# A change to a kernel

A Trainium2 kernel in raw Bass. Each change is traced through the code before it is run; then its result is given, and at the end why.

## The inputs

From the reference program:

~~~python
D_MODEL = 1024
BATCH = 1
SEQ = 256
DEPTH = 2
HEAD_DIM = 64
ROPE_THETA = 10000.0
NORM_EPS = 1e-6
NEG_INF = -1e30
D_FF = 4 * D_MODEL
Q_BLOCK = 128
MAX_POS_OFFSET = 4096
MLA_HEADS = 8
MLA_Q_RANK = 384
MLA_KV_RANK = 256
MLA_NOPE = 64
MLA_ROPE = 32
MLA_V = 64
DIL_CONFIGS = ((128, 1), (512, 4), (2048, 16))
DIL_GROUPS = len(DIL_CONFIGS)
DIL_HEADS = 4
DIFF_HEADS = 4
DIFF_DIM = 64
MOBA_HEADS = 8
MOBA_BLOCK = 256
MOBA_TOPK = 3
MOBA_Q_CHUNK = 32
N_EVEN = (DEPTH + 1) // 2
N_ODD = DEPTH // 2
EVEN_IN = MLA_Q_RANK + MLA_KV_RANK + MLA_ROPE + 3 * DIL_GROUPS * DIL_HEADS * HEAD_DIM
EVEN_OUT = MLA_HEADS * MLA_V + DIL_HEADS * HEAD_DIM
ODD_IN = 3 * DIFF_HEADS * 2 * DIFF_DIM + 3 * MOBA_HEADS * HEAD_DIM
ODD_OUT = DIFF_HEADS * 2 * DIFF_DIM + MOBA_HEADS * HEAD_DIM
DEPTH_2 = 1
GRID_W = 64
CTX_LEN = 256
MIX_WIDTH = D_MODEL // 2
GQA_HEADS = MIX_WIDTH // HEAD_DIM
GQA_KV_HEADS = GQA_HEADS // 4
NA_HEADS = MIX_WIDTH // HEAD_DIM
NA_WIN_ROWS = 8
N_BRANCHES = 4
def setup_inputs(seed=0):
    out = dict(first_inputs(seed))
    for name, value in second_inputs(seed + 1).items():
        if name != "x":
            out[name + "_2"] = value
    return out
def setup_inputs(seed=0):
    import zlib
    import numpy as np
    out = dict(_drawn_inputs(seed))
    spreads = {}
    factors = {'mla_q_lat_norm': 8.0,
     'mla_kv_lat_norm': 5.971,
     'mla_q_norm': 6.568,
     'mla_k_norm': 5.599,
     'dil_q_norm': 8.0,
     'dil_k_norm': 8.0,
     'diff_q_norm': 4.539,
     'diff_k_norm': 8.0,
     'diff_subln': 3.087,
     'moba_q_norm': 8.0,
     'moba_k_norm': 8.0,
     'norm1_g_2': 8.0,
     'q_norm_g_2': 8.0,
     'k_norm_g_2': 8.0,
     'na_rpb_2': 64.0,
     'conv_b_2': 64.0,
     'conv_norm_g_2': 62.477,
     'final_norm_g_2': 8.284,
     'norm2_g_2': 8.0,
     'router_bias_2': 4.167}
    for name, (base, spread) in spreads.items():
        noise = np.random.default_rng([zlib.crc32(name.encode()), seed]).standard_normal(out[name].shape)
        drawn = base * np.exp(spread * noise) if base else spread * noise
        out[name] = __import__('jax').numpy.asarray(drawn.astype(out[name].dtype))
    for name, factor in factors.items():
        out[name] = (out[name] * factor).astype(out[name].dtype)
    return out
~~~

## The kernel

This version passes the check below. Parts that the changes do not touch are left out, as marked.

~~~python
from contextlib import ExitStack
import numpy as np
import concourse.bass as bass
from concourse import mybir
F32 = mybir.dt.float32
I32 = mybir.dt.int32
R32 = mybir.dt.float32r
ALU = mybir.AluOpType
ACT = mybir.ActivationFunctionType
AX = mybir.AxisListType.X
P = 128
D = 1024
SEQ = 256
KT = D // P
TT = SEQ // P
W = 512
FF = 4 * D
HD = 64
EPS = 1e-6
NEG = -1e30
QR, KVR, NOPE, ROPE, MH = 384, 256, 64, 32, 8
QKD = NOPE + ROPE
DIL = ((128, 1), (512, 4), (2048, 16))
DG, DH = 3, 4
E_IN = QR + KVR + ROPE + 3 * DG * DH * HD
E_OUT = MH * HD + DH * HD
O_IN = 6 * 512
NEXP, EFF = 16, 512
GATE0 = 3840
TAPS = 31
PADT = SEQ + TAPS - 1
LAM_INIT = 0.8 - 0.6 * float(np.exp(-0.3))
RING = 4
SLOT = KT * W
NST = 8
TWO_PI = 2.0 * float(np.pi)
PI_LO = 3.1415925
CONSTS = (("ident", 128), ("c0", 128), ("c1", 256), ("d0", 384), ("d1", 768), ("na", 512), ("ax", 128),
          ("invf", 48), ("tri", 16))
DFT = (("CL", 512), ("SL", 512), ("CD", 128), ("SD", 128))
COLS = (("c", 24), ("adab", 144), ("nmix", 16), ("nmlp", 16), ("n1", 8), ("n2", 8), ("qlat", 3), ("kvlat", 2),
        ("subln", 1), ("convw", 124), ("convb", 4), ("convg", 4))
ROWS = (("mlaq", 96), ("mlak", 96), ("dilq", 64), ("dilk", 64), ("diffq", 64), ("diffk", 64), ("mobaq", 64),
        ("mobak", 64), ("gqaq", 64), ("gqak", 64), ("lam", 256), ("rbias", 16))
def offsets(parts):
    at, out = 0, {}
    for name, n in parts:
        out[name] = (at, at + n)
        at += n
    return out, at
def shape_constants():
# ... lines 52 to 69 left out
    out["invf"] = np.tile(np.concatenate([f, f32_])[None], (P, 1))
    out["tri"] = np.tile((np.arange(4)[None, :] < np.arange(4)[:, None]).astype(np.float32).reshape(1, 16), (P, 1))
# ... lines 72 to 79 left out
def weight_stream(t):
    S = []
    def add(name, src, k, n):
        S.append((name, src.rearrange("(k p) n -> p k n", p=P), k, n))
    def mod(l, j):
        w = t["ada_w"][l] if l < 2 else t["w_mod_2"][0]
        add(("mod", l, j), w[:, j * W:(j + 1) * W], KT, W)
    for j in range(4):
        mod(0, j)
    for i in range(6):
        n = min(W, E_IN - i * W)
        add(("ein", i), t["even_w_in"][0][:, i * W:i * W + n], KT, n)
        mod(0, 4 + i)
    mod(0, 10)
    mod(0, 11)
    add(("uq",), t["mla_w_uq"][0].rearrange("r h d -> r (h d)"), 3, 768)
    add(("ukv",), t["mla_w_ukv"][0].rearrange("r h d -> r (h d)"), 2, 1024)
    for n in range(2):
        add(("eout", n), t["even_w_out"][0][:, n * W:(n + 1) * W], 6, W)
    def mlp(l):
        for j in range(FF // W):
            add(("w1", l, j), t["mlp_w1"][l][:, j * W:(j + 1) * W], KT, W)
            for m in mod_in_mlp(j):
                mod(l + 1, m)
            add(("w2", l, j), t["mlp_w2"][l][j * W:(j + 1) * W, :], 4, D)
    mlp(0)
    for i in range(6):
        add(("oin", i), t["odd_w_in"][0][:, i * W:(i + 1) * W], KT, W)
    for n in range(2):
        add(("oout", n), t["odd_w_out"][0][:, n * W:(n + 1) * W], KT, W)
    mlp(1)
    for i, (a, n) in enumerate(IN2):
        add(("in2", i), t["w_in_2"][0][:, a:a + n], KT, n)
    for b in range(4):
        add(("gate", 2 * b), t["w_in_2"][0][:, GATE0 + 2 * b * W:GATE0 + (2 * b + 1) * W], KT, W)
        add(("branch", b), t["w_branch_2"][0, b], 4, D)
        add(("gate", 2 * b + 1), t["w_in_2"][0][:, GATE0 + (2 * b + 1) * W:GATE0 + (2 * b + 2) * W], KT, W)
    for n in range(2):
        add(("out2", n), t["w_out_2"][0][:, n * W:(n + 1) * W], KT, W)
    return S
def mod_in_mlp(j):
    return (j,) if j < 4 else (2 * j - 4, 2 * j - 3)
IN2 = ((0, 512), (512, 256), (768, 512), (1280, 512), (1792, 512), (2304, 512), (2816, 512), (3328, 512))
CTX_AT = {1: 0, 3: 256, 4: 768}
MODSEQ = [(0, j) for j in range(12)] + [(1, j) for j in range(12)]
for _j in range(12):
    MODSEQ += [(2, _j)] + ([(3, _j)] if _j < 4 else [])
def spread(ap, dim, n):
    ap = ap.unsqueeze(dim)
    shape = list(ap.shape)
    shape[dim] = n
    return ap.broadcast_to(shape)
def units():
    out = []
    for ph, heads in (("dil", DH), ("mla", MH), ("diff", 4), ("moba", 8), ("gqa", 8), ("na", 8)):
        out += [(ph, h, t) for h in range(heads) for t in range(TT)]
    return out
def program(nc, t, out):
    stream = weight_stream(t)
    number = {s[0]: n for n, s in enumerate(stream)}
    NSTREAM = len(stream)
    CO, NCO = offsets(CONSTS)
    CC, NCC = offsets(COLS)
    CR, NCR = offsets(ROWS)
    UNITS = units()
    ctx = ExitStack()
    with ctx:
        def sb(name, n, dt=F32):
            return ctx.enter_context(nc.sbuf_tensor(name, [P, n], dt))
        sems = {}
        def S(name):
            if name not in sems:
                sems[name] = ctx.enter_context(nc.semaphore(name))
            return sems[name]
# ... lines 154 to 157 left out
        X = sb("X", TT * D)[:, :].rearrange("p (t n) -> p t n", t=TT)
# ... lines 159 to 161 left out
        U = sb("U", 6144)
        AUX = sb("AUX", 4608)
        QK = sb("QK", 4608)
        def at(name, first, n):
            return nc.alloc_sbuf_tensor_at(name, [P, n], R32, offset=arena + 4 * first)
        WH = at("WH", 0, 4096)[:, :].rearrange("p (s n) -> p s n", s=4)
        WL = at("WL", 4096, 4096)[:, :].rearrange("p (s n) -> p s n", s=4)
        HH = at("HH", 8192, 1024)[:, :].rearrange("p (k n) -> p k n", k=4)
        HL = at("HL", 9216, 1024)[:, :].rearrange("p (k n) -> p k n", k=4)
        XH = at("XH", 10240, 2048)[:, :].rearrange("p (k n) -> p k n", k=KT)
        XL = at("XL", 12288, 2048)[:, :].rearrange("p (k n) -> p k n", k=KT)
        OTb = sb("OT", KT * SEQ)
        OT = OTb[:, :].rearrange("p (k n) -> p k n", k=KT)
        G = sb("G", 4 * D)[:, :].rearrange("p (s n) -> p s n", s=4)
# ... lines 176 to 178 left out
        acc = scratch[:, 0:2 * W].rearrange("p (s n) -> p s n", s=2)
        tmp = scratch[:, 2 * W:4 * W].rearrange("p (s n) -> p s n", s=2)
        nab = scratch[:, :].rearrange("p (s t n) -> p s t n", s=2, t=2)
        ones = sb("ones", P)
        zero = sb("zero", 1)
        cond = sb("cond", 24)
# ... lines 185 to 198 left out
        ps = ctx.enter_context(nc.psum_tensor("ps", [P, 8, W], F32))
        DF, NDFT = offsets(DFT)
# ... lines 201 to 224 left out
        YF = AUX[:, 0:1024].rearrange("p (k n) -> p k n", k=4)
        Z = YF
        YC = AUX[:, 1024:2048].rearrange("p (k n) -> p k n", k=4)
# ... lines 228 to 231 left out
        def chunk(name):
            n = number[name]
            _, _, k, w = stream[n]
            s = n % RING
            return ring[:, s * SLOT:s * SLOT + k * w].rearrange("p (k n) -> p k n", k=k)
        def arrived(eng, name):
            n = number[name]
            eng.wait_ge(S(f"loaded{n % RING}"), 16 * (n // RING + 1))
            return chunk(name)
# ... lines 241 to 257 left out
        def last_in(s):
            return stream[max(range(s, NSTREAM, RING))][0]
        def quarter(w, i):
            return w[:, :, i * P:(i + 1) * P] if w.shape[1] == KT else w[:, i:i + 1, :]
        def split_slot(cu, k):
            return [w[:, cu % 4, :].rearrange("p (k n) -> p k n", k=k) for w in (WH, WL)]
        def expert_unit(e, j, i):
            c, q = (i % 2, i // 2) if i < 8 else (2, i - 8)
            m = 3 * j + c
            s, k = m % RING, KT if c < 2 else 4
            w = ring[:, s * SLOT:(s + 1) * SLOT].rearrange("p (k n) -> p k n", k=k)
            return s, 16 * (loads_of[s] + m // RING + 1) + e * 12, quarter(w, q), KT if c < 2 else 1
        def qkt(off, tiles):
            return QK[:, off:off + tiles * SEQ].rearrange("p (k n) -> p k n", k=tiles)
        mlaQ, mlaK = qkt(0, 8), qkt(2048, 8)
        dilQ, dilK = qkt(0, 6), qkt(1536, 6)
        diffQ, diffK, mobaQ, mobaK = qkt(0, 4), qkt(1024, 4), qkt(2048, 4), qkt(3072, 4)
        gqaQ, gqaK, gqaC = qkt(0, 4), qkt(1024, 1), qkt(1280, 1)
        naQ, naK, naC = qkt(1536, 4), qkt(2560, 4), qkt(3584, 4)
        def half(ap, h, a, n):
            return ap[64 * (h % 2):64 * (h % 2) + 64, h // 2, a:a + n]
        def scores_of(u):
# ... lines 280 to 296 left out
        def softmax_of(u):
            ph, h, t = u
            nk = P * (t + 1)
            if ph == "dil":
                return [(0, DG * nk, con(f"d{t}"))]
            if ph == "diff":
                return [(m * nk, nk, con(f"c{t}")) for m in range(2)]
            if ph in ("mla", "moba"):
                return [(0, nk, con(f"c{t}"))]
            if ph == "gqa":
                return [(0, 2 * SEQ, zero[:, :].broadcast_to([P, W]))]
            return [(0, 2 * SEQ, nab[:, h % 2, t, :])]
# ... lines 309 to 326 left out
        def blocks_of(u):
            return sum(len(v) for _, v in values_of(u))
# ... lines 329 to 331 left out
        def output_of(u):
            ph, h, t = u
            if ph == "diff":
                return OkO[:, t, h * P:(h + 1) * P]
            ok = {"mla": OkE, "dil": OkE, "moba": OkO, "gqa": OkB, "na": OkB}[ph]
            c = (0 if ph in ("mla", "gqa") else 512) + h * HD
            return ok[:, t, c:c + HD]
        def wide(u):
            return u[0] == "dil"
        def pt_bank(i):
            b = 4 if wide(UNITS[i]) else 4 + i % 2
            return ps[:, b:b + 2, :].rearrange("p b n -> p (b n)") if wide(UNITS[i]) else ps[:, b, :]
        def s_bank(i):
            return ps[:, 2 * (i % 2):2 * (i % 2) + 2, :].rearrange("p b n -> p (b n)")
        def span(ph):
            ids = [i for i, u in enumerate(UNITS) if u[0] == ph]
            return ids[0], ids[-1] + 1
# ... lines 349 to 373 left out
        TRPH = ("dil", "mla", "otE", "odd", "otO", "b2", "otB")
        tr0 = {}
        at = 0
        for ph in TRPH:
# ... lines 378 to 404 left out
        HPH = ("dilq", "dilk", "mla", "odd0", "odd1", "odd3", "odd4", "gq", "gk")
        hc0 = {}
        at = 0
        for ph in HPH:
            hc0[ph] = at
            at += len(head_calls(ph))
        def calls_until(ph):
            return hc0[ph] + len(head_calls(ph))
# ... lines 413 to 428 left out
        for ph in ("ein", "lat", "oin", "in2"):
            g0[ph] = at
            at += len(groups(ph))
        def small_loads():
            return [(X, t["x"][0].rearrange("(t p) n -> p t n", p=P)), (consts[:, :], t["consts"]), (cols[:, :], t["cols"]),
                    (rows[:, :], t["rows"].partition_broadcast(P)), (posi[:, :], t["positions"]),
                    (wrt[:, :].rearrange("p (k n) -> p k n", k=KT), t["w_router_2"].rearrange("(k p) n -> p k n", p=P))]
        NSMALL = len(small_loads())
        RES = ("eout", "mlp0", "oout", "mlp1", "out2")
        NORMS = ("mix0", "mlp0", "mix1", "mlp1", "mix2", "ctx2", "mlp2")
# ... lines 439 to 467 left out
        def _(pe):
            mm = nc.tensor.matmul
            pe.wait_ge(S("consts_in"), 16 * NSMALL)
            pe.wait_ge(S("ones_set"), 2)
            def mm3(o, lh, ll, rh, rl, start, stop):
                mm(o, lh, rh, start=start, stop=False)
                mm(o, lh, rl, start=False, stop=False)
                return mm(o, ll, rh, start=False, stop=stop)
            def mod_sum(q):
                pe.wait_ge(S("mod_acc"), q + 1)
                if q:
                    pe.wait_ge(S("mod_fin"), q)
                mm(ps[:, 6, :], ones[:, :], acc[:, q % 2, :], start=True, stop=True).then_inc(S("mod_sum"), 1)
            def norm_transposes(i):
                pe.wait_ge(S("norm_scaled"), 2 * (i + 1))
                for k in range(KT):
                    n = KT * i + k
                    if n >= 4 and k % 2 == 0:
                        pe.wait_ge(S("norm_out"), n - 2)
                    for tt in range(TT):
                        last = nc.tensor.transpose(ps[:, 4 + (k // 2) % 2, 256 * (k % 2) + P * tt:256 * (k % 2) + P * tt + P],
                                                   xs[:, tt, k * P:(k + 1) * P], ident)
                    last.then_inc(S("norm_tr"), 1)
# ... lines 491 to 503 left out
            def head_transposes(ph, j0=0, j1=None):
                for j, (src, dst) in list(enumerate(tr_list(ph)))[j0:j1]:
                    n = tr0[ph] + j
                    if n >= 4 and n % 2 == 0:
                        pe.wait_ge(S("qkt_out"), n - 2)
                    for tt in range(TT):
                        s = src(tt)
                        d = s.shape[-1]
                        last = nc.tensor.transpose(ps[0:d, 4 + (n // 2) % 2, 256 * (n % 2) + P * tt:256 * (n % 2) + P * tt + P],
                                                   s, ident)
                    last.then_inc(S("qkt"), 1)
            def attention(ph):
                a, b = span(ph)
                def score(i):
                    if i >= 2:
                        pe.wait_ge(S("masked"), i - 1)
                    for c, q, k, n in scores_of(UNITS[i]):
                        last = mm(s_bank(i)[:, c:c + n], q, k, start=True, stop=True)
                    last.then_inc(S("scored"), 1)
                def transposes(i):
                    pe.wait_ge(S("exped"), i + 1)
                    lag = 1 if wide(UNITS[i]) else 2
                    if i >= lag:
                        pe.wait_ge(S("pt_out"), i - lag + 1)
                    for j in range(blocks_of(UNITS[i])):
                        last = nc.tensor.transpose(pt_bank(i)[:, j * P:(j + 1) * P], Eb[:, i % 3, j * P:(j + 1) * P], ident)
                    last.then_inc(S("pt"), 1)
                def weigh(i):
                    pe.wait_ge(S("pt_out"), i + 1)
                    if i >= 2:
                        pe.wait_ge(S("o_out"), i - 1)
                    n = 0
                    for (c0, c1), vs in values_of(UNITS[i]):
                        for j, v in enumerate(vs):
                            last = mm(ps[:, 6 + i % 2, c0:c1], PTb[:, i % 2, n * P:(n + 1) * P], v,
                                      start=(j == 0), stop=(j == len(vs) - 1))
                            n += 1
                    last.then_inc(S("weighed"), 1)
                for i in range(a, b + 3):
                    if i < b:
                        score(i)
                    if a <= i - 2 < b:
                        transposes(i - 2)
                    if a <= i - 3:
                        weigh(i - 3)
            def out_projection(name, nk, r):
                for n in range(2):
                    wt = arrived(pe, (name, n))
                    for tt in range(TT):
                        for k in range(nk):
                            last = mm(ps[:, 2 * n + tt, :], (M2 if name == "out2" else OT)[:, k, P * tt:P * tt + P],
                                      wt[:, k, :], start=(k == 0), stop=(k == nk - 1))
                        last.then_inc(S("res"), 1)
            def mlp(l, q0, r):
                qd = [q0]
                for j in range(FF // W):
                    for f in range(4):
                        cu, n = 64 * l + 8 * j + f, 32 * l + 4 * j + f
                        wh, wl = split_slot(cu, KT)
                        pe.wait_ge(S("lo_done"), cu + 1)
                        if n >= 2:
                            pe.wait_ge(S("hid_read"), 3 * (n - 1))
                        for k in range(KT):
                            last = mm3(ps[:, 4 + n % 2, 0:SEQ], wh[:, k, :], wl[:, k, :], XH[:, k, :], XL[:, k, :],
                                       start=(k == 0), stop=(k == KT - 1))
                        last.then_inc(S("hid"), 1)
                    for k in range(4):
                        cu = 64 * l + 8 * j + 4 + k
                        wh, wl = split_slot(cu, 1)
                        pe.wait_ge(S("lo_done"), cu + 1)
                        pe.wait_ge(S("hid_out"), 32 * l + 4 * j + k + 1)
                        for n in range(2):
                            for tt in range(TT):
                                c, cn = slice(P * tt, P * tt + P), slice(n * W, (n + 1) * W)
                                last = mm3(ps[:, 2 * n + tt, :], HH[:, k, c], HL[:, k, c], wh[:, 0, cn], wl[:, 0, cn],
                                           start=(j == 0 and k == 0), stop=(j == 7 and k == 3))
                                if j == 7 and k == 3:
                                    last.then_inc(S("res"), 1)
                        if not (j == 7 and k == 3):
                            last.then_inc(S("w2_used"), 1)
                    for m in mod_in_mlp(j):
                        mod_sum(qd[0])
                        qd[0] += 1
                        if l == 1 and m < 4:
                            mod_sum(qd[0])
                            qd[0] += 1
            for q in range(4):
                mod_sum(q)
            norm_transposes(0)
            pe.wait_ge(S("norm_out"), KT)
            projections("ein", after=lambda name: mod_sum(4 + name[1]) if name[0] == "ein" else None)
            pe.wait_ge(S("lat_scaled"), 1)
            for k in range(5):
# ... lines 597 to 607 left out
            head_transposes("dil")
            pe.wait_ge(S("qkt_out"), tr0["mla"])
            pe.wait_ge(S("proj_out"), g0["oin"])
            pe.wait_ge(S("mod_fin"), 12)
            attention("dil")
            pe.wait_ge(S("roped"), calls_until("mla"))
            head_transposes("mla")
            pe.wait_ge(S("qkt_out"), tr0["otE"])
            attention("mla")
            pe.wait_ge(S("o_out"), span("mla")[1])
            head_transposes("otE")
            pe.wait_ge(S("qkt_out"), tr0["odd"])
            out_projection("eout", 6, 0)
            norm_transposes(1)
            pe.wait_ge(S("split_x"), 1)
            mlp(0, 12, 1)
            norm_transposes(2)
            pe.wait_ge(S("norm_out"), 3 * KT)
            def after_odd(name):
                if name[1] == 4:
                    pe.wait_ge(S("roped"), calls_until("odd1"))
                    head_transposes("odd", 0, 8)
            projections("oin", after_odd)
            pe.wait_ge(S("qkt_out"), tr0["odd"] + 8)
            pe.wait_ge(S("proj_out"), g0["in2"])
            attention("diff")
            pe.wait_ge(S("roped"), calls_until("odd4"))
            head_transposes("odd", 8, 16)
            pe.wait_ge(S("qkt_out"), tr0["otO"])
            attention("moba")
            pe.wait_ge(S("sub_done"), 1)
            pe.wait_ge(S("o_out"), span("moba")[1])
            head_transposes("otO")
            pe.wait_ge(S("qkt_out"), tr0["b2"])
            out_projection("oout", 8, 2)
            norm_transposes(3)
            pe.wait_ge(S("split_x"), 2)
            mlp(1, 24, 3)
            norm_transposes(4)
            norm_transposes(5)
            pe.wait_ge(S("norm_out"), 6 * KT)
            def after_b2(name):
                if name[1] == 3:
                    pe.wait_ge(S("roped"), calls_until("gk"))
                    head_transposes("b2", 0, 6)
                if name[1] == 5:
                    head_transposes("b2", 6, None)
# ... lines 655 to 673 left out
            CL = dft("CL").rearrange("p (t n) -> p t n", t=2)
            SL = dft("SL").rearrange("p (t n) -> p t n", t=2)
# ... lines 676 to 681 left out
            for g in range(4):
                pe.wait_ge(S("dft1_out"), g + 1)
                b, c = 4 + g // 2, SEQ * (g % 2)
                mm(ps[:, b, c:c + SEQ], dft("CD"), Z12[:, g, 0:SEQ], start=True, stop=False)
                mm(ps[:, b, c:c + SEQ], dft("SD"), Z12[:, g, SEQ:2 * SEQ], start=False, stop=True).then_inc(S("dft2"), 1)
            pe.wait_ge(S("dft2_out"), 4)
            pe.wait_ge(S("conv_sq"), 1)
# ... lines 689 to 755 left out
        def _(act):
            A = nc.scalar.activation
            for dst, src in small_loads():
                act.dma_start(dst, src).then_inc(S("consts_in"), 16)
            act.wait_ge(S("consts_in"), 16 * NSMALL)
            A(cond[:, :], col("c"), ACT.Silu).then_inc(S("cond"), 1)
            act.wait_ge(S("angles"), 2)
            A(rope[:, 0:192], rope[:, 0:192], ACT.Sin).then_inc(S("sines"), 1)
            A(lam[:, 2:4], lam[:, 0:2], ACT.Exp).then_inc(S("lam_exp"), 1)
            def square_sums(i, src):
                for tt in range(TT):
                    A(xs[:, tt, :], src[:, tt, :], ACT.Square, accum_out=ss[:, 2 * (i % 2) + tt:2 * (i % 2) + tt + 1]) \
                        .then_inc(S("norm_sq"), 1)
            def norm_out(i, dst):
                l, v = ((0, 0), (0, 3), (1, 0), (1, 3), (2, 0), (3, 0), (2, 3))[i]
                act.wait_ge(S("coef"), i + 1)
                for k in range(KT):
                    act.wait_ge(S("norm_tr"), KT * i + (k | 1) + 1)
                    p = ps[:, 4 + (k // 2) % 2, 256 * (k % 2):256 * (k % 2) + 256]
                    ins = A(dst[:, k, :], p, ACT.Identity, bias=modc[:, l, v, k:k + 1], scale=coef[:, i, k:k + 1])
                    if i in (1, 3, 6):
                        ins = A(XH[:, k, :], p, ACT.Identity, bias=modc[:, l, v, k:k + 1], scale=coef[:, i, k:k + 1])
                    ins.then_inc(S("norm_out"), 1)
            def proj_out(ph, place, only=None):
                for j, (name, _, nk, tt, c, w) in enumerate(groups(ph)):
                    if only is not None and name[1] not in only:
                        continue
                    g = g0[ph] + j
                    act.wait_ge(S("proj"), g + 1)
                    cps = place(j, name, tt, c, w, ps[:, g % 4, 0:w])
                    for dst, src, *scale in cps:
                        last = A(dst, src, ACT.Copy, scale=scale[0] if scale else 1.0)
                    last.then_inc(S("proj_out"), 1)
            def qkt_out(ph, j0=0, j1=None):
                for j, (src, dst) in list(enumerate(tr_list(ph)))[j0:j1]:
                    n = tr0[ph] + j
                    act.wait_ge(S("qkt"), (n | 1) + 1)
                    d = dst.shape[0]
                    gain = col("subln")[:, 0:1] if ph == "otO" and j < 4 else 1.0
                    A(dst, ps[0:d, 4 + (n // 2) % 2, 256 * (n % 2):256 * (n % 2) + 256], ACT.Copy, scale=gain) \
                        .then_inc(S("qkt_out"), 1)
            def head_squares(ph, projected):
                act.wait_ge(S("proj_out"), projected)
                for n, (x, *_) in enumerate(head_calls(ph)):
                    c = hc0[ph] + n
                    if c >= 2:
                        act.wait_ge(S("heads_summed"), c - 1)
                    h, d = x.shape[1], x.shape[2]
                    A(sqb[:, c % 2, 0:h * d].rearrange("p (h d) -> p h d", h=h), x, ACT.Square).then_inc(S("heads_sq"), 1)
            def attention(ph):
                a, b = span(ph)
                for i in range(a, b + 2):
                    if i < b:
                        act.wait_ge(S("masked"), i + 1)
                        for j, (c, n, _) in enumerate(softmax_of(UNITS[i])):
                            last = A(Eb[:, i % 3, c:c + n], Eb[:, i % 3, c:c + n], ACT.Exp, bias=mx[:, i % NST, j:j + 1],
                                     scale=-1.0, accum_out=sm[:, i % NST, j:j + 1])
                        last.then_inc(S("exped"), 1)
                    if i - 2 >= a:
                        m = i - 2
                        n = P * blocks_of(UNITS[m])
                        act.wait_ge(S("pt"), m + 1)
                        if m >= 2:
                            act.wait_ge(S("weighed"), m - 1)
                        A(PTb[:, m % 2, 0:n], pt_bank(m)[:, 0:n], ACT.Copy).then_inc(S("pt_out"), 1)
            def mlp_hi(l, u):
                j, i = u // 8, u % 8
                cu = 64 * l + u
                w = arrived(act, ("w1", l, j) if i < 4 else ("w2", l, j))
                if u >= 4:
                    if i < 4:
                        act.wait_ge(S("w2_used"), 31 * l + 4 * (j - 1) + i + 1)
                    else:
                        act.wait_ge(S("hid"), 32 * l + 4 * j + i - 4 + 1)
                A(split_slot(cu, KT if i < 4 else 1)[0], quarter(w, i % 4), ACT.Copy).then_inc(S("hi_done"), 1)
            def mlp(l):
                for n in range(32):
                    m = 32 * l + n
                    act.wait_ge(S("hid"), m + 1)
                    if m >= 2:
                        act.wait_ge(S("hid_out"), m - 1)
                    r, sq = tmp[:, m % 2, 0:SEQ], tmp[:, m % 2, SEQ:2 * SEQ]
                    A(r, ps[:, 4 + m % 2, 0:SEQ], ACT.Relu).then_inc(S("hid_read"), 1)
                    act.wait_ge(S("hid_read"), 3 * m + 1)
                    A(HH[:, n % 4, :], r, ACT.Square).then_inc(S("hid_read"), 1)
                    A(sq, r, ACT.Square).then_inc(S("hid_read"), 1)
                    mlp_hi(l, 8 * (n // 4) + 4 + n % 4)
                    if n % 4 == 3 and n < 31:
                        for f in range(4):
                            mlp_hi(l, 8 * (n // 4 + 1) + f)
# ... lines 846 to 859 left out
            for k in range(5):
                act.wait_ge(S("lat_tr"), min((k | 1) + 1, 5))
                gain = col("qlat")[:, k:k + 1] if k < 3 else col("kvlat")[:, k - 3:k - 2]
                A(cT[:, k, :], ps[:, 4 + (k // 2) % 2, 256 * (k % 2):256 * (k % 2) + 256], ACT.Copy, scale=gain) \
                    .then_inc(S("lat_out"), 1)
            def lat_place(j, name, tt, c, w, p):
                if name[0] == "uq":
                    return [(AUX[:, 768 * tt + c:768 * tt + c + w], p)]
                h0 = c // P
                v = p.rearrange("p (h d) -> p h d", d=P)
                return [(Km[:, tt, h0:h0 + 4, 0:NOPE], v[:, :, 0:NOPE]), (Vm[:, tt, h0:h0 + 4, :], v[:, :, NOPE:])]
# ... lines 871 to 910 left out
            def in2_place(j, name, tt, c, w, p):
                i = name[1]
                seen = [g for g in groups("in2")[:j] if g[0] == name]
                if len(seen) >= 2:
                    return [(Uc[:, tt, CTX_AT[i]:CTX_AT[i] + w], p)]
                dst = U2[:, tt, IN2[i][0]:IN2[i][0] + w]
                if i == 0:
                    return [(dst.rearrange("p (j g d) -> p g j d", g=2, d=HD), p.rearrange("p (g j d) -> p g j d", g=2, d=HD))]
                return [(dst, p, HD ** -0.5) if i == 2 else (dst, p)]
# ... lines 920 to 953 left out
            def expert_hi(e, j, i):
                s, load, w, k = expert_unit(e, j, i)
                act.wait_ge(S(f"loaded{s}"), load)
                if i < 3:
                    act.wait_ge(S("w2_used"), 62 + 3 * j - 2 + i + e * 3)
                elif i == 3:
                    act.wait_ge(S("res"), 20 + 4 * j + e * 4)
                elif i % 2 == 0:
                    act.wait_ge(S("gate_used"), 4 * j + (i - 4) // 2 + 1 + e * 4)
                else:
                    act.wait_ge(S("merge"), 32 + 4 * j + (i - 4) // 2 + 1 + e * 4)
                A(split_slot(i, k)[0], w, ACT.Copy).then_inc(S("hi_done"), 1)
# ... lines 966 to 970 left out
            def expert(e, j, last=False):
                def silu(f):
                    act.wait_ge(S("merge"), 32 + 4 * j + f + 1 + e * 4)
                    act.wait_ge(S("merge_out"), 32 + 4 * j + f - 1 + e * 4)
                    A(tmp[:, f % 2, 0:SEQ], ps[:, 4 + f % 2, 0:SEQ], ACT.Silu).then_inc(S("merge_act"), 1)
                for f in range(4):
                    expert_hi(e, j, 4 + 2 * f)
                    expert_hi(e, j, 5 + 2 * f)
                    silu(f)
                if not last:
                    for i in range(4):
                        expert_hi(e, j + 1, i)
# ... lines 983 to 990 left out
        def _(pool):
            pool.memset(ones[:, :], 1.0).then_inc(S("ones_set"), 1)
            pool.memset(zero[:, :], 0.0).then_inc(S("ones_set"), 1)
            pool.wait_ge(S("consts_in"), 16 * NSMALL)
            def gate_bias(l):
                for i, v in enumerate((2, 5)):
                    b = (t["ada_b"][l] if l < 2 else t["b_mod_2"][0])[v * D:(v + 1) * D]
                    pool.dma_start(G[:, 2 * (l % 2) + i, :], b.partition_broadcast(P)) \
                        .then_inc(S(f"gate_bias{l}"), 16)
            links = [0]
            def link(ins):
                links[0] += 1
                ins.then_inc(S("pool_chain"), 1)
                pool.wait_ge(S("pool_chain"), links[0])
            def rotate(ph):
                for n, (x, _, _, cos, sin, r0, pairs) in enumerate(head_calls(ph)):
# ... lines 1007 to 1027 left out
                    pool.wait_ge(S("roped"), hc0[ph] + n + 1)
            def mlp(l):
                for j in range(FF // W):
                    for i in range(8):
                        cu = 64 * l + 8 * j + i
                        hi, lo = split_slot(cu, KT if i < 4 else 1)
                        src = quarter(chunk(("w1", l, j) if i < 4 else ("w2", l, j)), i % 4)
                        pool.wait_ge(S("hi_done"), cu + 1)
                        pool.tensor_tensor(out=lo, in0=src, in1=hi.bitcast(F32), op=ALU.subtract).then_inc(S("lo_done"), 1)
            def expert(e, j):
                for i in range(12):
                    _, _, src, k = expert_unit(e, j, i)
                    hi, lo = split_slot(i, k)
                    pool.wait_ge(S("hi_done"), 128 + 12 * j + i + 1 + e * 12)
                    pool.tensor_tensor(out=lo, in0=src, in1=hi.bitcast(F32), op=ALU.subtract).then_inc(S("lo_done"), 1)
            def na_bias(h):
                if h >= 2:
                    pool.wait_ge(S("masked"), span("na")[0] + 2 * (h - 1))
                pool.dma_start(nab[:, h % 2, :, 0:256], t["na_bias"][h].rearrange("(t p) n -> p t n", p=P)) \
                    .then_inc(S("nab_in"), 16)
            def na_mask(h):
                pool.wait_ge(S("nab_in"), 16 * (h + 1))
                pool.tensor_tensor(out=nab[:, h % 2, :, 0:256], in0=nab[:, h % 2, :, 0:256],
                                   in1=con("na").rearrange("p (t n) -> p t n", t=2), op=ALU.add).then_inc(S("nab"), 1)
# ... lines 1052 to 1080 left out
        def _(dve):
            V = nc.vector
            chain = [0]
            def link(ins):
                chain[0] += 1
                ins.then_inc(S("dve_chain"), 1)
                dve.wait_ge(S("dve_chain"), chain[0])
            def ts(o, i, a, b=None, p=ALU.mult, q=ALU.add):
                if b is None:
                    return V.tensor_scalar(o, i, a, None, p)
                return V.tensor_scalar(o, i, a, b, p, q)
            def tt_(o, a, b, op=ALU.mult):
                return V.tensor_tensor(o, a, b, op)
            def stt(o, a, s, b, p=ALU.mult, q=ALU.add):
                return V.scalar_tensor_tensor(out=o, in0=a, scalar=s, in1=b, op0=p, op1=q)
            def rstd(y, x, inv_n, scale=None):
                n = x.shape[-1]
                v, xh = (wn[:, i, 0:n] for i in range(2))
                link(ts(v, x, inv_n, EPS))
                ts(xh, v, -0.5)
                link(ts(y.bitcast(I32), v.bitcast(I32), -0.5, 1597463007.0))
                for _ in range(3):
                    link(tt_(v, y, y))
                    link(tt_(v, v, xh))
                    link(stt(y, v, 1.5, y, ALU.add, ALU.mult))
                if scale is not None:
                    link(ts(y, y, scale))
            def norm_heads(ph):
                for n, (x, gain, scale, *_) in enumerate(head_calls(ph)):
                    c = hc0[ph] + n
                    h, d = x.shape[1], x.shape[2]
                    dve.wait_ge(S("heads_sq"), c + 1)
                    V.reduce_sum(ss[:, 16:16 + h], sqb[:, c % 2, 0:h * d].rearrange("p (h d) -> p h d", h=h), axis=AX) \
                        .then_inc(S("heads_summed"), 1)
                    dve.wait_ge(S("heads_summed"), c + 1)
                    rstd(wn[:, 2, 0:h], ss[:, 16:16 + h], 1.0 / d, scale)
                    link(tt_(x, x, spread(wn[:, 2, 0:h], 2, d)))
                    tt_(x, x, spread(gain, 1, h)).then_inc(S("heads_scaled"), 1)
            def mod_acc(q):
                l, j = MODSEQ[q]
                name = ("mod", min(l, 2), j)
                w = arrived(dve, name)
                a = acc[:, q % 2, :]
                c0 = 8 * min(l, 3) if l > 1 else 0
                c0 = {0: 0, 1: 0, 2: 8, 3: 16}[l]
                link(ts(a, w[:, 0, :], cond[:, c0:c0 + 1]))
                for k in range(1, KT):
                    ins = stt(a, w[:, k, :], cond[:, c0 + k:c0 + k + 1], a)
                    if k < KT - 1:
                        link(ins)
                ins.then_inc(S("mod_acc"), 1)
            def mod_fin(q):
                l, j = MODSEQ[q]
                v, hf = j // 2, j % 2
                dve.wait_ge(S("mod_sum"), q + 1)
                p = ps[:, 6, :]
                if v in (2, 5):
                    dve.wait_ge(S(f"gate_bias{l}"), 32)
                    g = G[:, 2 * (l % 2) + v // 3, hf * W:(hf + 1) * W]
                    tt_(g, g, p, ALU.add).then_inc(S("mod_fin"), 1)
                    dve.wait_ge(S("mod_fin"), q + 1)
                    return
                w4 = mtmp.rearrange("p (c n) -> p c n", c=4)
                link(tt_(w4, p.rearrange("p (c n) -> p c n", c=4), spread(ident, 1, 4)))
                m = modc[:, l, v, 4 * hf:4 * hf + 4]
                link(V.reduce_sum(m, w4, axis=AX))
                bias = col("adab")[:, 48 * min(l, 2) + 8 * v + 4 * hf:48 * min(l, 2) + 8 * v + 4 * hf + 4]
                tt_(m, m, bias, ALU.add).then_inc(S("mod_fin"), 1)
                dve.wait_ge(S("mod_fin"), q + 1)
            def norm(i, src):
                l, v = ((0, 1), (0, 4), (1, 1), (1, 4), (2, 1), (3, 1), (2, 4))[i]
                gain = (col("nmix")[:, 0:8], col("nmlp")[:, 0:8], col("nmix")[:, 8:16], col("nmlp")[:, 8:16],
                        col("n1"), col("n1"), col("n2"))[i]
                stt(coef[:, i, :], modc[:, l, v, :], 1.0, gain, ALU.add, ALU.mult).then_inc(S("coef"), 1)
                dve.wait_ge(S("norm_sq"), 2 * i + 2)
                r = ss[:, 4:6]
                rstd(r, ss[:, 2 * (i % 2):2 * (i % 2) + 2], 1.0 / D)
                for tt in range(TT):
                    ts(xs[:, tt, :], src[:, tt, :], r[:, tt:tt + 1]).then_inc(S("norm_scaled"), 1)
            def split_x(i, n):
                for k in range(KT):
                    dve.wait_ge(S("norm_out"), KT * i + k + 1)
                    last = tt_(XL[:, k, :], hT[:, k, :], XH[:, k, :].bitcast(F32), ALU.subtract)
                last.then_inc(S("split_x"), 1)
            def mlp_lo(l, j):
                for f in range(4):
                    n = 32 * l + 4 * j + f
                    dve.wait_ge(S("hid_read"), 3 * n + 3)
                    tt_(HL[:, f, :], tmp[:, n % 2, SEQ:2 * SEQ], HH[:, f, :].bitcast(F32), ALU.subtract) \
                        .then_inc(S("hid_out"), 1)
            def mlp(l, q):
                q0 = q
                for j in range(FF // W):
                    mlp_lo(l, j)
                    for m in mod_in_mlp(j):
                        for _ in range(2 if l == 1 and m < 4 else 1):
                            mod_acc(q)
                            if q > q0:
                                mod_fin(q - 1)
                            q += 1
                mod_fin(q - 1)
            def residual(r, s):
                for n in range(2):
                    for tt in range(TT):
                        m = 2 * n + tt
                        dve.wait_ge(S("res"), 4 * r + m + 1)
                        link(tt_(xs[:, tt, n * W:(n + 1) * W], ps[:, m, :], G[:, s, n * W:(n + 1) * W]))
                        x = X[:, tt, n * W:(n + 1) * W]
                        tt_(x, x, xs[:, tt, n * W:(n + 1) * W], ALU.add).then_inc(S("res_out"), 1)
                dve.wait_ge(S("res_out"), 4 * r + 4)
            def attention(ph, between=None):
                a, b = span(ph)
                for i in range(a, b + 4):
                    if i < b:
                        dve.wait_ge(S("scored"), i + 1)
                        if i >= 3:
                            dve.wait_ge(S("pt"), i - 2)
                        if ph == "na" and i % 2 == 0:
                            dve.wait_ge(S("nab"), (i - a) // 2 + 1)
                        for j, (c, n, mask) in enumerate(softmax_of(UNITS[i])):
                            pc = j * W
                            last = V.tensor_tensor_reduce(out=Eb[:, i % 3, c:c + n], in0=s_bank(i)[:, pc:pc + n], in1=mask[:, 0:n],
                                                          scale=-1.0, scalar=3e38, op0=ALU.add, op1=ALU.min,
                                                          accum_out=mx[:, i % NST, j:j + 1])
                        last.then_inc(S("masked"), 1)
                    if a <= i - 4:
                        m = i - 4
                        dve.wait_ge(S("weighed"), m + 1)
                        o = ps[:, 6 + m % 2, :]
                        n = 2 if ph == "diff" else 1
                        link(V.reciprocal(rc[:, m % NST, 0:n], sm[:, m % NST, 0:n]))
                        if ph == "diff":
                            t2 = wn[:, 2, 0:P]
                            link(stt(t2, o[:, P:2 * P], rc[:, m % NST, 1:2], spread(lam[:, 5], 1, P), ALU.mult, ALU.mult))
                            stt(output_of(UNITS[m]), o[:, 0:P], rc[:, m % NST, 0:1], t2).then_inc(S("o_out"), 1)
                        else:
                            ts(output_of(UNITS[m]), o[:, 0:HD], rc[:, m % NST, 0:1]).then_inc(S("o_out"), 1)
                    if between:
                        between(i)
            def sub_norm():
                dve.wait_ge(S("o_out"), span("diff")[1])
                sq = hTb[:, 0:1024].rearrange("p (t h d) -> p t h d", t=2, h=4)
                o = OkO[:, :, 0:512].rearrange("p t (h d) -> p t h d", h=4)
                for tt in range(TT):
                    last = tt_(sq[:, tt], o[:, tt], o[:, tt])
                link(last)
                link(V.reduce_sum(ss[:, 16:24], hTb[:, 0:1024].rearrange("p (g d) -> p g d", d=P), axis=AX))
                rstd(wn[:, 2, 0:8], ss[:, 16:24], 1.0 / P, 1.0 - LAM_INIT)
                for tt in range(TT):
                    last = tt_(o[:, tt], o[:, tt], spread(wn[:, 2, 4 * tt:4 * tt + 4], 2, P))
                last.then_inc(S("sub_done"), 1)
            cw = col("convw").rearrange("p (c j) -> p c j", c=4)
            TAP_ORDER = [TAPS // 2] + [j for j in range(TAPS) if j != TAPS // 2]
# ... lines 1234 to 1265 left out
            link(tt_(tm, tm, sn, ALU.max))
            ts(cs, tm, -1.0, float(np.pi / 2)).then_inc(S("angles"), 1)
            lv = row("lam").rearrange("p (i d) -> p i d", i=4)
            for i in range(2):
                link(V.tensor_tensor_reduce(out=rw[:, 3, 0:64], in0=lv[:, 2 * i, :], in1=lv[:, 2 * i + 1, :], scale=1.0,
                                            scalar=0.0, op0=ALU.mult, op1=ALU.add, accum_out=lam[:, i:i + 1]))
            V.engine_nop().then_inc(S("angles"), 1)
            dve.wait_ge(S("cond"), 1)
            for q in range(4):
                mod_acc(q)
# ... lines 1276 to 1299 left out
            for q in (7, 8):
                mod_acc(q)
                mod_fin(q - 1)
            norm_heads("dilk")
            for q in (9, 10, 11):
                mod_acc(q)
                mod_fin(q - 1)
            mod_fin(11)
            norm_heads("mla")
            attention("dil")
            attention("mla")
            residual(0, 0)
            norm(1, X)
            split_x(1, 0)
            mlp(0, 12)
            residual(1, 1)
            norm(2, X)
            for c in (0, 1, 3, 4):
                norm_heads(f"odd{c}")
            attention("diff")
            attention("moba", between=lambda i: sub_norm() if i == span("moba")[0] + 4 else None)
            residual(2, 2)
            norm(3, X)
            split_x(3, 1)
            mlp(1, 24)
            residual(3, 3)
            norm(4, X)
            dve.wait_ge(S("ctx_in"), 16)
            dve.wait_ge(S("norm_tr"), 5 * KT)
            norm(5, ctx_x)
            norm_heads("gq")
            norm_heads("gk")
            for f in range(4):
                dve.wait_ge(S("glu_sig"), f + 1)
# ... lines 1334 to 1367 left out
            tri = con("tri").rearrange("p (a b) -> p a b", a=4)
            def ranks(dst, v, n, w1, w2):
                for g in range(n):
                    a = spread(v[:, g, :], 1, 4)
                    b = spread(v[:, g, :], 2, 4)
                    tt_(w1[:, g], a, b, ALU.is_gt)
                    last = tt_(w2[:, g], a, b, ALU.is_equal)
                link(last)
                link(tt_(w2, w2, spread(tri, 1, n)))
                link(tt_(w1, w1, w2, ALU.add))
                link(V.reduce_sum(dst, w1, axis=AX))
# ... lines 1379 to 1396 left out
            with dve.Fori(0, NEXP // 4) as it:
                e = it * 4
                for j in range(4):
# ... lines 1400 to 1407 left out
                    for n in range(2):
                        for tt in range(TT):
# ... lines 1410 to 1413 left out
                            y = accY[:, tt, n * W:(n + 1) * W]
                            stt(y, ps[:, m, :], gt[:, bass.ds(16 * tt + e + j, 1)], y).then_inc(S("res_out"), 1)
            dve.wait_ge(S("res_out"), 20 + 4 * NEXP)
            for tt in range(TT):
# ... lines 1418 to 1423 left out
            for tt in range(TT):
                stt(xs[:, tt, :], X[:, tt, :], ss[:, 4 + tt:5 + tt], G[:, 2, :], ALU.mult, ALU.mult).then_inc(S("final_done"), 1)
def kernel(**inputs):
    import concourse.bacc as _bacc
# ... lines 1428 to 1430 left out
    def col(v):
        return v.reshape(-1, P).T
# ... lines 1433 to 1452 left out
    aps = {n: nc.dram_tensor("in_" + n, v.shape, mybir.dt.from_np(v.dtype), kind="ExternalInput").ap() for n, v in arr.items()}
    out = nc.dram_tensor("out_0", (1, SEQ, D), F32, kind="ExternalOutput").ap()
# ... lines 1455 to 1458 left out
~~~

## The check

Each version is built for the chip and then run in the instruction-level simulator with its race detector on. The run must end, and the outputs must be finite and agree with the reference within bounds. A version can fail by a data race, a semaphore race, a deadlock, NaN or inf, wrong values, a read of memory that it has not written, or a refusal by the build. The simulator fills memory that was never written with NaN and refuses most reads of bytes that still belong to an earlier tile. The race detector takes semaphore waits and drains, with what follows from them, as order. Queue order serves between TensorE's matmuls and transposes, except in the row-tile case below; on another engine it does not order a compute instruction's write after an earlier compute instruction's read, whatever the distance. It also counts as data races, when nothing orders them, two engines on one PSUM bank and 32-partition quadrant, reads included; two matmuls from different row tiles of one tiling mode into one bank and quadrant; and two Pool instructions in which different Q7 cores both read or both write the same 16 partitions, the cores being counted from each operand's start partition. A wait on an engine's compute instruction covers its earlier compute instructions. Most reads of SBUF or PSUM bytes last written under another tensor's name are refused, padding included.

## Change 1, to the kernel above

~~~diff
--- before.py
+++ after.py
@@ -94,17 +94,21 @@
     mod(0, 11)
     add(("uq",), t["mla_w_uq"][0].rearrange("r h d -> r (h d)"), 3, 768)
     add(("ukv",), t["mla_w_ukv"][0].rearrange("r h d -> r (h d)"), 2, 1024)
+    for j in MOD_IN_ATT["mla"][0][1]:
+        mod(1, j)
     for n in range(2):
         add(("eout", n), t["even_w_out"][0][:, n * W:(n + 1) * W], 6, W)
     def mlp(l):
         for j in range(FF // W):
             add(("w1", l, j), t["mlp_w1"][l][:, j * W:(j + 1) * W], KT, W)
-            for m in mod_in_mlp(j):
+            add(("w2", l, j), t["mlp_w2"][l][j * W:(j + 1) * W, :], 4, D)
+            for m in mod_in_mlp(l, j):
                 mod(l + 1, m)
-            add(("w2", l, j), t["mlp_w2"][l][j * W:(j + 1) * W, :], 4, D)
     mlp(0)
     for i in range(6):
         add(("oin", i), t["odd_w_in"][0][:, i * W:(i + 1) * W], KT, W)
+    for j in MOD_IN_ATT["moba"][0][1]:
+        mod(2, j)
     for n in range(2):
         add(("oout", n), t["odd_w_out"][0][:, n * W:(n + 1) * W], KT, W)
     mlp(1)
@@ -117,8 +121,11 @@
     for n in range(2):
         add(("out2", n), t["w_out_2"][0][:, n * W:(n + 1) * W], KT, W)
     return S
-def mod_in_mlp(j):
-    return (j,) if j < 4 else (2 * j - 4, 2 * j - 3)
+def mod_in_mlp(l, j):
+    if l == 0:
+        return (4 + j,)
+    return (2 + j,) if j < 6 else (2 * j - 4, 2 * j - 3)
+MOD_IN_ATT = {"mla": ((1, (0, 1, 2, 3)), 12, 4), "moba": ((2, (0, 1)), 24, 4)}
 IN2 = ((0, 512), (512, 256), (768, 512), (1280, 512), (1792, 512), (2304, 512), (2816, 512), (3328, 512))
 CTX_AT = {1: 0, 3: 256, 4: 768}
 MODSEQ = [(0, j) for j in range(12)] + [(1, j) for j in range(12)]
@@ -267,6 +274,8 @@
             s, k = m % RING, KT if c < 2 else 4
             w = ring[:, s * SLOT:(s + 1) * SLOT].rearrange("p (k n) -> p k n", k=k)
             return s, 16 * (loads_of[s] + m // RING + 1) + e * 12, quarter(w, q), KT if c < 2 else 1
+        def mod_bank(q):
+            return 1 if any(q0 <= q < q0 + n for _, q0, n in MOD_IN_ATT.values()) else 6
         def qkt(off, tiles):
             return QK[:, off:off + tiles * SEQ].rearrange("p (k n) -> p k n", k=tiles)
         mlaQ, mlaK = qkt(0, 8), qkt(2048, 8)
@@ -477,7 +486,7 @@
                 pe.wait_ge(S("mod_acc"), q + 1)
                 if q:
                     pe.wait_ge(S("mod_fin"), q)
-                mm(ps[:, 6, :], ones[:, :], acc[:, q % 2, :], start=True, stop=True).then_inc(S("mod_sum"), 1)
+                mm(ps[:, mod_bank(q), :], ones[:, :], acc[:, q % 2, :], start=True, stop=True).then_inc(S("mod_sum"), 1)
             def norm_transposes(i):
                 pe.wait_ge(S("norm_scaled"), 2 * (i + 1))
                 for k in range(KT):
@@ -546,6 +555,8 @@
                         transposes(i - 2)
                     if a <= i - 3:
                         weigh(i - 3)
+                    if ph in MOD_IN_ATT and (i - a) % 4 == 1 and i - a >= 5:
+                        mod_sum(MOD_IN_ATT[ph][1] + (i - a) // 4 - 1)
             def out_projection(name, nk, r):
                 for n in range(2):
                     wt = arrived(pe, (name, n))
@@ -581,7 +592,7 @@
                                     last.then_inc(S("res"), 1)
                         if not (j == 7 and k == 3):
                             last.then_inc(S("w2_used"), 1)
-                    for m in mod_in_mlp(j):
+                    for m in mod_in_mlp(l, j):
                         mod_sum(qd[0])
                         qd[0] += 1
                         if l == 1 and m < 4:
@@ -620,7 +631,7 @@
             out_projection("eout", 6, 0)
             norm_transposes(1)
             pe.wait_ge(S("split_x"), 1)
-            mlp(0, 12, 1)
+            mlp(0, 16, 1)
             norm_transposes(2)
             pe.wait_ge(S("norm_out"), 3 * KT)
             def after_odd(name):
@@ -642,7 +653,7 @@
             out_projection("oout", 8, 2)
             norm_transposes(3)
             pe.wait_ge(S("split_x"), 2)
-            mlp(1, 24, 3)
+            mlp(1, 28, 3)
             norm_transposes(4)
             norm_transposes(5)
             pe.wait_ge(S("norm_out"), 6 * KT)
@@ -1116,24 +1127,30 @@
                     rstd(wn[:, 2, 0:h], ss[:, 16:16 + h], 1.0 / d, scale)
                     link(tt_(x, x, spread(wn[:, 2, 0:h], 2, d)))
                     tt_(x, x, spread(gain, 1, h)).then_inc(S("heads_scaled"), 1)
-            def mod_acc(q):
+            def mod_acc(q, k0=0, k1=KT):
                 l, j = MODSEQ[q]
-                name = ("mod", min(l, 2), j)
-                w = arrived(dve, name)
+                w = arrived(dve, ("mod", min(l, 2), j))
                 a = acc[:, q % 2, :]
-                c0 = 8 * min(l, 3) if l > 1 else 0
                 c0 = {0: 0, 1: 0, 2: 8, 3: 16}[l]
-                link(ts(a, w[:, 0, :], cond[:, c0:c0 + 1]))
-                for k in range(1, KT):
-                    ins = stt(a, w[:, k, :], cond[:, c0 + k:c0 + k + 1], a)
+                for k in range(k0, k1):
+                    c = cond[:, c0 + k:c0 + k + 1]
+                    ins = ts(a, w[:, k, :], c) if k == 0 else stt(a, w[:, k, :], c, a)
                     if k < KT - 1:
                         link(ins)
-                ins.then_inc(S("mod_acc"), 1)
+                    else:
+                        ins.then_inc(S("mod_acc"), 1)
+            def mod_between(ph, i):
+                _, q0, n = MOD_IN_ATT[ph]
+                r = i - span(ph)[0]
+                if r % 4 == 3 and r >= 7:
+                    mod_fin(q0 + r // 4 - 1)
+                if r < 4 * n:
+                    mod_acc(q0 + r // 4, 2 * (r % 4), 2 * (r % 4) + 2)
             def mod_fin(q):
                 l, j = MODSEQ[q]
                 v, hf = j // 2, j % 2
                 dve.wait_ge(S("mod_sum"), q + 1)
-                p = ps[:, 6, :]
+                p = ps[:, mod_bank(q), :]
                 if v in (2, 5):
                     dve.wait_ge(S(f"gate_bias{l}"), 32)
                     g = G[:, 2 * (l % 2) + v // 3, hf * W:(hf + 1) * W]
@@ -1172,7 +1189,7 @@
                 q0 = q
                 for j in range(FF // W):
                     mlp_lo(l, j)
-                    for m in mod_in_mlp(j):
+                    for m in mod_in_mlp(l, j):
                         for _ in range(2 if l == 1 and m < 4 else 1):
                             mod_acc(q)
                             if q > q0:
@@ -1307,21 +1324,25 @@
             mod_fin(11)
             norm_heads("mla")
             attention("dil")
-            attention("mla")
+            attention("mla", between=lambda i: mod_between("mla", i))
             residual(0, 0)
             norm(1, X)
             split_x(1, 0)
-            mlp(0, 12)
+            mlp(0, 16)
             residual(1, 1)
             norm(2, X)
             for c in (0, 1, 3, 4):
                 norm_heads(f"odd{c}")
             attention("diff")
-            attention("moba", between=lambda i: sub_norm() if i == span("moba")[0] + 4 else None)
+            def between_moba(i):
+                if i == span("moba")[0] + 4:
+                    sub_norm()
+                mod_between("moba", i)
+            attention("moba", between=between_moba)
             residual(2, 2)
             norm(3, X)
             split_x(3, 1)
-            mlp(1, 24)
+            mlp(1, 28)
             residual(3, 3)
             norm(4, X)
             dve.wait_ge(S("ctx_in"), 16)
~~~

### Trace

1. Diff in order.
- `weight_stream`: four `mod(1, j)` chunks enter before `eout`, two `mod(2, j)` before `oout`; inside `mlp`, `w2` moves ahead of the mods.
- `mod_in_mlp(l, j)` replaces the old table; `MOD_IN_ATT` gives q 12..15 to "mla", 24..27 to "moba".
- `mod_bank(q)`: PSUM bank 1 for those q, else 6; used in `mod_sum` and `mod_fin`.
- PE `attention`: `mod_sum` at offsets 5, 9, 13, 17.
- `mlp` starting q: 16 and 28, on PE and on DVE.
- `mod_acc` takes a k range; the dead first `c0` line goes.
- `mod_between`: two k per unit, and `mod_fin` at r = 7, 11, 15, 19.
- `attention("mla")` and `attention("moba")` on DVE receive it.

2. Is every modulation vector still covered once? For l=0, j=0..7 gives mods 4..11, which are q 16..23. For l=1, j<6 gives 2..7, then (8,9) and (10,11). Mods 2 and 3 are doubled, so 12 trips from q=28 end at 39. `MODSEQ` has 24+16 = 40 entries, and q 24..27 are (2,0),(3,0),(2,1),(3,1), matching chunks `mod(2,0)` and `mod(2,1)`. The counts agree.

3. Does the ring still turn? Stream numbers: 4 mods are 0..3, ein/mod pairs 4..15, mods 16 and 17, uq 18, ukv 19, `mod(1,0..3)` 20..23, eout 24 and 25. With `RING = 4`, chunk 24 replaces 20, whose user is `mod_acc(12)`, finished at r=3. Chunks 20..23 replace 16..19, whose consumers precede "mla" attention. In an MLP trip, w1, w2 and one mod leave room for the next w1; with two mods the slot it needs holds the current w1. The `last_use` body is left out, so its exact release counts cannot be checked; the order of users on the printed lines has no cycle.

4. Do the split accumulations chain? In `mod_acc(q0, 0, 2)`, k=0 is `ts` and k=1 is `stt`, both linked. The last call (6, 8) links k=6, and k=7 carries `mod_acc`. Each `link` waits on `dve_chain`, so an `attention` step between two calls does no harm. Column `c0` keeps its effective value. The acc slot at r=8 is q0+2, the same parity as q0; `mod_fin(q0)` at r=7 has already waited for `mod_sum` ≥ q0+1, so the matmul that read the slot is over. What else aliases `scratch` and `mtmp` is partly in omitted lines.

5. Can PE and DVE block each other? PE at r=5 does `mod_sum(12)`: it needs `mod_acc` ≥ 13 (DVE r=3) and `mod_fin` ≥ 12 (before attention). DVE r=3 needs `scored` for its own unit and `pt` for the unit three back, both issued by PE before r=5. DVE r=7 needs `mod_sum` 13 from PE r=5. At PE r=17, `mod_sum(15)` needs `mod_acc` 16 (DVE r=15) and `mod_fin` 15 (`mod_fin(14)`, DVE r=15). DVE r=15 waits on PE steps up to 15 and `mod_sum(14)` at r=13. PE's loop reaches r=18 and DVE's r=19, so all four trips run. No cycle.

6. Is bank 1 free during these phases? `s_bank(i)` spans banks 0-1 for even i and 2-3 for odd. "mla" and "moba" have one softmax part at column 0 with nk ≤ 256, so DVE reads only bank 0 or 2. `scores_of` is left out, but `masked` consumes just those columns. "dil" reached 768 columns only on odd units, in banks 2-3, and "diff" used `pc = W`, bank 1 on even units. Their reads precede the first `mod_acc` of the next phase on DVE, and PE waits for that increment before writing bank 1. The entry is ordered. Between successive sums, `pe.wait_ge(S("mod_fin"), q)` orders DVE's bank 1 read before the next write.

7. What orders the last bank 1 read before the bank's next user? On DVE at i = b+3 (r=19), the attention body issues the last output: `ts(output_of(UNITS[m]), ...).then_inc(S("o_out"), 1)`. Only after that comes `between(i)`, which runs `mod_fin(15)`. That function waits for `mod_sum` 16, then reads `p = ps[:, mod_bank(q), :]`, bank 1, through `tt_(w4, p.rearrange(...), ...)`. Here j=3, v=1, so the non-gate path is taken.

8. PE after its loop: `pe.wait_ge(S("o_out"), span("mla")[1])`, then `head_transposes("otE")`, then `pe.wait_ge(S("qkt_out"), tr0["odd"])`, then `out_projection("eout", 6, 0)`. The first pair n=0, tt=0 writes bank 0; n=0, tt=1 writes `ps[:, 2 * n + tt, :]` = bank 1, all 512 columns. `o_out` covers DVE only up to the last output, which is before `mod_fin(15)`. The `qkt_out` increments come from ScalarE's copies, which wait on PE's own `qkt`.

9. Could a weight arrival close it? `arrived(pe, ("eout", 0))` needs chunk 24, which follows chunk 20's release. The omitted release line may name an accumulation or even a finish of an early q, but chunk 20 belongs to q=12, three modulations before q=15. Chunk 25, replacing `mod(1,1)`, is waited on only at n=1, after bank 1 is written. No printed wait on `mod_fin` ≥ 16 stands on PE before that matmul; the next one is inside `mlp(0, 16, 1)`, at `mod_sum(16)`.

10. So DVE's read of bank 1 in `mod_fin(15)` and PE's matmul into bank 1 are unordered, over all partitions. The Trainium skill's PSUM page says two engines on one bank and quadrant at once raise a collision, reads included, and that the hardware does not arbitrate. The transposes and six bank 0 matmuls make overlap less likely in time, but they are no order. If PE wins, the vector for q=15 is also wrong.

11. The same hole recurs in "moba": `mod_fin(27)` at r=19 follows the last `o_out`, while PE waits on `sub_done` (set at r=4), `o_out` and `qkt_out`, then `out_projection("oout", 8, 2)` writes bank 1.

12. Weighing: streams, counts, accumulation and entry into bank 1 hold on the printed lines. The exit from bank 1 after "mla" lacks a wait and is met first, on every schedule as far as ordering goes; the "moba" exit repeats it. The forecast is a data race between VectorE's `mod_fin(15)` read and TensorE's `eout` matmul on PSUM bank 1.

Verdict before the run: it fails with a data race (chance of passing: 7 in 100).

### Result

The version failed with a data race.

~~~text
PsumBankConflict: PSUM bank conflict (core 0): PE WRITE(ps) and the earlier DVE READ(ps) both use PSUM bank 1, partitions 0-31, and nothing orders them: the earlier instruction is DVE instruction #450 and engine PE is only synchronized with DVE instructions through #449.
Prior Instruction I-11757 : DVE TensorTensor wait:S[mod_sum]>=16 out=[dt.float32@wn_set:[[768, 128], [1, 512]]] in=[dt.float32@ps_set+512:[[4096, 128], [1, 512]], dt.float32@consts_set:[[2368, 128], [0, 4], [1, 128]]] op=AluOpType.mult  update:S[dve_chain]++1
Current Instruction I-1019 :  PE Matmult out=[dt.float32@ps_set+512:[[4096, 128], [1, 512]]] in=[dt.float32@ring_set:[[16384, 128], [1, 512]], dt.float32@OT_set+128:[[2048, 128], [1, 128]]] start_tensor_calc=True stop_tensor_calc=False tile_size=(128, 128) tile_position=(0, 0) 
~~~

## Trying a fix

Step 7 found it, with steps 8 to 11: the DVE TensorTensor waiting on mod_sum>=16, instruction #450, is `mod_fin(15)`'s first read of bank 1. PE, synchronized only through #449, writes that bank in I-1019 of `eout`. `mod_fin(27)` before `oout` needs the same cure.

~~~diff
--- before.py
+++ after.py
@@ -629,4 +629,5 @@
             head_transposes("otE")
             pe.wait_ge(S("qkt_out"), tr0["odd"])
+            pe.wait_ge(S("mod_fin"), 16)
             out_projection("eout", 6, 0)
             norm_transposes(1)
@@ -651,4 +652,5 @@
             head_transposes("otO")
             pe.wait_ge(S("qkt_out"), tr0["b2"])
+            pe.wait_ge(S("mod_fin"), 28)
             out_projection("oout", 8, 2)
             norm_transposes(3)
~~~

Each `mod_fin(q)` adds one, so counts 16 and 28 follow the bank 1 reads of q=15 and q=27. DVE reaches both from `mod_sum` matmuls that PE issued at offset 17, before the new waits, so they close no cycle. What remains is a fault the first one hid: a ring release or an alias on left-out lines, in the reordered MLP stream or in "moba". The earlier phases ran clean, which makes a pass likely. Chance of passing: 85 in 100.

The patched version passed the check.

The run confirms that the reported race is gone, which the wait for 16 orders, and that with both waits no later fault shows in the simulator; the patched version was not run on a chip. It cures the fault and keeps the whole change. Each wait also holds back the bank 0 matmuls of its projection, which did not need it. The `oout` wait was not tested alone, and the failing run never reached "moba".

## Why change 1 failed

The Trainium skill's PSUM page gives the deciding rule: two engines on one bank and 32-partition quadrant need an order, reads included. Before the change `mod_fin` read bank 6, outside the projections' banks 0 to 3, and no modulation ran in these phases.

A chip does not arbitrate: by that page overlap raises `PSUM_COLLISION` and mostly spoils the read, and a late read takes projection data. How often they would meet was not measured.

The trace in hindsight. The forecast before the run was right. Steps 7 and 8 decided it, and they hold. The message also settles step 9's doubt about an unseen release line, since no arrival gave PE the missing order. Step 3's use of `last_use`, step 4's aliasing and step 6's use of `scores_of` rested partly on left-out lines; the patched version, with the same streams and bank use, supports them under the simulator. Step 11's second hole was not reached by the failing run; the code shows it, and the patched version orders it.

To carry over. When a PSUM read is moved in time or to another bank, check that the next access to that bank and quadrant by another engine is ordered after the read, by a wait on the read or on a later compute instruction or drain of its engine, especially for a last trip placed after the loop's own completion increment.
